# A change to a kernel

A Trainium2 kernel in Tile. Each change is traced through the code before it is run; then its result is given, and at the end why.

## The inputs

From the reference program:

~~~python
D_MODEL = 2048
BATCH = 1
SEQ = 256
DEPTH = 1
GRID_W = 64
WIN_H = 8
WIN_W = 16
Q_BLOCK = 128
HEAD_DIM = 128
NA_WIDTH = D_MODEL // 2
NA_HEADS = NA_WIDTH // HEAD_DIM
SSM_WIDTH = D_MODEL // 4
SSM_CH = 16
SSM_GROUPS = SSM_WIDTH // SSM_CH
SSM_STATE = 64
MEM_WIDTH = D_MODEL // 4
MEM_HEADS = 4
MEM_HEAD_DIM = MEM_WIDTH // MEM_HEADS
N_MEM = 256
MIX_WIDTH = NA_WIDTH + SSM_WIDTH + MEM_WIDTH
IN_WIDTH = 3 * NA_WIDTH + SSM_WIDTH + MEM_WIDTH
D_FF = 4 * D_MODEL
EPS = 1e-6
DT_MIN = 1e-3
DT_MAX = 1e-1
LAM_RE_MAX = -1e-4
kernel_name = "hybrid_natten_s5_memory_block"
_first_inputs = setup_inputs
_narrow_inputs = setup_inputs
~~~

The reference program's inputs, by name, type and shape:

~~~text
x: float32 [1, 256, 2048]
mem: float32 [1, 256, 2048]
norm_mix_pre: float32 [1, 2048]
w_in: float32 [1, 2048, 4096]
na_rpb: float32 [1, 8, 15, 31]
ssm_lam_re: float32 [1, 2, 32, 64]
ssm_lam_im: float32 [1, 2, 32, 64]
ssm_log_dt: float32 [1, 2, 32]
ssm_b_re: float32 [1, 2, 32, 64, 16]
ssm_b_im: float32 [1, 2, 32, 64, 16]
ssm_c_re: float32 [1, 2, 32, 16, 64]
ssm_c_im: float32 [1, 2, 32, 16, 64]
ssm_d: float32 [1, 32, 16]
w_glu: float32 [1, 512, 512]
b_glu: float32 [1, 512]
mem_norm: float32 [1, 2048]
w_mem_kv: float32 [1, 2048, 1024]
out_norm_na: float32 [1, 1024]
out_norm_ssm: float32 [1, 512]
out_norm_mem: float32 [1, 512]
w_out: float32 [1, 2048, 2048]
norm_mix_post: float32 [1, 2048]
norm_mlp_pre: float32 [1, 2048]
w_ff1: float32 [1, 2048, 8192]
w_ff2: float32 [1, 8192, 2048]
norm_mlp_post: float32 [1, 2048]
~~~

## The kernel

This version passes the check below. Parts that the changes do not touch are left out, as marked.

~~~python
import math
from contextlib import ExitStack
import numpy as np
import concourse.bass as bass
import concourse.tile as tile
from concourse import mybir
from concourse._compat import with_exitstack
from concourse.masks import make_identity
F32 = mybir.dt.float32
F32R = mybir.dt.float32r
I32 = mybir.dt.int32
AF = mybir.ActivationFunctionType
ALU = mybir.AluOpType
AX = mybir.AxisListType
PSUM = bass.MemoryType.PSUM
S = 256
D = 2048
KT = D // 128
DFF = 4 * D
GRID_W = 64
WIN_H = 8
WIN_W = 16
NAH = 8
MEMH = 4
EPS = 1e-6
LAM_RE_MAX = -1e-4
NB = S // 4
LEV = 6
SCALE = 128 ** -0.5
MASKED = -3.0e38
CH = 8
G1 = 6
HALF = DFF // 2 // 128
LASTK = 12
MARGIN = 200.0
MARGIN1 = 1200.0
NORM_ACT = 0
SH_V = 1e9
SH_G = 500.0
BACK_V, BACK_G, BACK_A = 2600.0, 4000.0, 2200.0
WARM0, WARM1 = 7, 10
GLU_AT = 1
V_PRE, V_MEM, V_NA, V_SSM, V_MO, V_POST, V_MLP, V_BGLU, V_D, NV = 0, 16, 32, 40, 44, 48, 64, 80, 84, 88
def plan():
    p = []
    def k_outer(m, cols, rows=KT):
        for k in range(rows):
            p.extend((m, k, c) for c in cols)
    def out_outer(m, cols, ks):
        for c in cols:
            p.extend((m, k, c) for k in ks)
    k_outer("w_in", list(range(24, 28)) + list(range(28, 32)))
    k_outer("w_mem_kv", range(8), KT - 2)
    for cols in (range(4), range(4, 8)):
        for k in range(KT - 2, KT):
            p.extend(("w_mem_kv", k, c) for c in cols)
    for g in range(2):
        k_outer("w_in", range(16 + 4 * g, 20 + 4 * g))
# ... lines 59 to 78 left out
def stream(mats):
    p = plan()
    out = np.empty((len(p) // CH, 128, CH, 128), np.float32)
    flat = {n: w.reshape(w.shape[0] // 128, 128, w.shape[1] // 128, 128) for n, w in mats.items()}
    for i, (m, k, c) in enumerate(p):
        out[i // CH, :, i % CH, :] = flat[m][k, :, c, :]
    return out.reshape(len(p) // CH, 128, CH * 128)
@with_exitstack
def hybrid_kernel(ctx: ExitStack, tc: tile.TileContext, A: dict, out: bass.AP, dbg=None):
    nc = tc.nc
    ctx.enter_context(tc.manual_schedule())
    mult, add, sub = ALU.mult, ALU.add, ALU.subtract
    clk = dict(V=0.0, G=0.0, A=0.0, E=0.0)
    chain = [None, 0.0]
    def book(e, cost):
        t = max(clk[e], clk["E"])
        if chain[0] is not None and chain[0] != e:
            t = max(t, chain[1])
        clk[e] = t + cost
        if chain[0] is not None:
            chain[:] = [e, t + cost + MARGIN]
    class Engine:
        def __init__(self, e, raw):
            self.e, self.raw = e, raw
# ... lines 103 to 129 left out
    V, G, ACT, PE = (Engine(e, r) for e, r in zip("VGAE", (nc.vector, nc.gpsimd, nc.scalar, nc.tensor)))
    const = ctx.enter_context(tc.tile_pool(name="const", bufs=1))
    wpool = ctx.enter_context(tc.tile_pool(name="wpool", bufs=3))
    small = ctx.enter_context(tc.tile_pool(name="small", bufs=4))
    ps = ctx.enter_context(tc.tile_pool(name="ps", bufs=1, space=PSUM))
    def acc():
        return ps.tile([128, 512], F32, name="acc", tag="bank", bufs=6)
    def att():
        return ps.tile([128, 512], F32, name="att", tag="bank", bufs=6)
    def big():
        return ps.tile([128, 1024], F32, name="big", tag="big", bufs=1)
    def tt(eng, o, a, b, op):
        eng.tensor_tensor(o, a, b, op=op)
    def stt(o, a, s, b, op0, op1):
        V.scalar_tensor_tensor(o, a, s, b, op0=op0, op1=op1)
    def ts(o, a, s1, op0, s2=None, op1=None, eng=None):
        if op1 is None:
            (eng or V).tensor_scalar(o, a, s1, None, op0=op0)
        else:
            (eng or V).tensor_scalar(o, a, s1, s2, op0=op0, op1=op1)
    def act(o, i, f=AF.Copy, **kw):
        ACT.activation(o, i, f, **kw)
    def split(h, l, src, g):
        act(h, src, AF.Copy, scale=g)
        stt(l, src, g, h.bitcast(F32), mult, sub)
    BD2 = const.tile([128, 2, 7, 128], F32, name="BD2")
    V.memset(BD2.rearrange("p a b c -> p (a b c)"), 0.0)
    BD = BD2[:, 0]
    vecs = const.tile([128, NV], F32, name="vecs")
    nc.scalar.dma_start(vecs, A["vecs"])
    dummy = small.tile([128, 2], F32, name="dummy", bufs=1)
    act(dummy, BD[:, 0, 0:2], AF.Exp)
    lam = const.tile([128, 3, 32], F32, name="lam")
    nc.scalar.dma_start(lam, A["lam"])
    def keep_warm(p, n):
        for _ in range(n):
            PE.matmul(p[:, 0:128], BD[:, 0, :], BD[:, 1, :], start=True, stop=True, skip_group_check=True)
    keep_warm(acc(), WARM0)
    ident = const.tile([128, 128], F32, name="ident")
    make_identity(nc, ident)
    ones = const.tile([128, 2], F32, name="ones")
    G.memset(ones, 1.0)
    mhalf = const.tile([128, 2], F32, name="mhalf")
    G.memset(mhalf, -0.5)
    pmask = const.tile([128, 2], F32, name="pmask")
    V.tensor_reduce(pmask, ident.rearrange("p (a j c) -> p j a c", a=4, j=2), axis=AX.XY, op=add)
    def col(base, i=0):
        return vecs[:, base + i:base + i + 1]
    tasks = []
    BACK = dict(V=BACK_V, G=BACK_G, A=BACK_A)
    def spawn(gen, pri=1, uses="VA", after=None):
        i = sum(1 for t in tasks if t[0] <= pri)
        tasks.insert(i, [pri, gen, clk[after] + MARGIN + MARGIN1 if after else clk["E"], uses])
        return gen
    def live(gen):
        return any(t[1] is gen for t in tasks)
    def step(t):
        chain[:] = ["", clk["E"]]
        try:
            more = next(t[1])
            t[2] = clk["E"] if more or not chain[0] else chain[1] + (MARGIN1 if t[0] <= 1 else 0.0)
        except StopIteration:
            tasks[:] = [u for u in tasks if u is not t]
            more = False
        chain[0] = None
        return more
    def tick():
        for t in list(tasks):
            more = t[2] <= clk["E"]
            while more and all(clk[e] - clk["E"] < BACK[e] for e in t[3]):
                more = step(t)
    def drain(g):
        while live(g):
            me = next(t for t in tasks if t[1] is g)
            was = dict(clk)
            clk["E"] = max(clk["E"], me[2])
            step(me)
            if clk == was:
                for t in list(tasks):
                    if t is not me:
                        step(t)
                if clk == was:
                    clk["E"] += 500.0
    def after(ns):
        t = clk["E"] + ns
        while clk["E"] < t:
            yield
    def wait_for(g):
        while live(g):
            yield
    wsrc = A["w"]
    NCHUNK = wsrc.shape[0]
    AHEAD, PREF = 2, 3
# ... lines 223 to 233 left out
    def cuts(c):
        return [0, 256, 512, CH * 128] if c == 0 else [0, CH * 128]
    def w_dma(upto):
        while W.nd <= min(upto, NCHUNK - 1):
            c = W.nd
            for f in before_dma.pop(c, ()):
                f()
            W.raw[c] = wpool.tile([128, CH * 128], F32, name="wraw", tag="wraw", bufs=3)
            for a, b in zip(cuts(c), cuts(c)[1:]):
                nc.sync.dma_start(W.raw[c][:, a:b], wsrc[c][:, a:b])
            W.nd += 1
    def conv_high(c):
        w_dma(c)
        for f in before_conv.pop(c, ()):
            f()
        keep = LASTK // 2 if c >= NCHUNK - LASTK // 2 else 0
        W.con[c] = tuple((hold[0] if keep else wpool).tile([128, CH * 128], F32R, name=n, tag=n, bufs=keep or 3)
                         for n in ("wh", "wl"))
        if c:
            act(W.con[c][0], W.raw[c])
    def conv_low(c):
        h, l = W.con[c]
        r = W.raw.pop(c)
        for a, b in zip(cuts(c), cuts(c)[1:]):
            if c == 0:
                act(h[:, a:b], r[:, a:b])
            tt(V, l[:, a:b], r[:, a:b], h[:, a:b].bitcast(F32), sub)
        W.end[c] = max(clk["A"], clk["V"])
        w_dma(c + PREF)
    def w_conv(upto):
        while W.nv <= min(upto, NCHUNK - 1):
            conv_high(W.nv)
            conv_low(W.nv)
            W.nv += 1
# ... lines 268 to 283 left out
    def mm3(o, wh, wl, xh, xl, start, stop):
        PE.matmul(o, wh, xh, start=start, stop=False, skip_group_check=True)
        PE.matmul(o, wh, xl, start=False, stop=False, skip_group_check=True)
        PE.matmul(o, wl, xh, start=False, stop=stop, skip_group_check=True)
    def mm_tok(o, fh, fl, wh, wl, start, stop):
        PE.matmul(o, fh, wh, start=start, stop=False, skip_group_check=True)
        PE.matmul(o, fh, wl, start=False, stop=False, skip_group_check=True)
        PE.matmul(o, fl, wh, start=False, stop=stop, skip_group_check=True)
    def rms(srcs, inv, name, bank=att, bcast=True, root=None, copy=True):
        v = small.tile([128, 2], F32, name="rv", tag="rv")
# ... lines 294 to 303 left out
        r = const.tile([128, 2], F32, name="rs_" + name)
# ... lines 305 to 316 left out
        b = const.tile([128, 256], F32, name="rb_" + name, tag="rb", bufs=3)
# ... lines 318 to 320 left out
    def run(g):
        while True:
            try:
                next(g)
            except StopIteration as e:
                return e.value
    def rsqrt(r, v):
        h = small.tile([128, 2], I32, name="rh", tag="rh")
        y = small.tile([128, 2], F32, name="ry", tag="ry")
        t = small.tile([128, 2], F32, name="rt", tag="rt")
        ts(h, v.bitcast(I32), 1, ALU.logical_shift_right)
        ts(y.bitcast(I32), h, -1.0, mult, 1597463007.0, add)
        ts(v, v, 0.5, mult)
        for i in range(3):
            tt(V, t, y, y, mult)
            stt(t, t, 1.0 if i < 2 else -1.0, v, mult, mult)
            stt(r if i == 2 else y, t, -1.5 if i < 2 else 1.5, y, add, mult)
    def rsqrt_pool(r, v):
        n = v.shape[1]
        y = small.tile([128, 2], F32, name="ry", tag="ry")[:, 0:n]
        t = small.tile([128, 2], F32, name="rt", tag="rt")[:, 0:n]
        tt(G, y, v, mhalf[:, 0:n], ALU.pow)
        tt(V, t, y, y, mult)
        stt(t, t, -0.5, v, mult, mult)
        stt(r, t, 1.5, y, add, mult)
    A1 = ExitStack()
    A2 = ExitStack()
    a1 = A1.enter_context(tc.tile_pool(name="a1", bufs=1, side="left"))
    a2 = A2.enter_context(tc.tile_pool(name="a2", bufs=1, side="right"))
    xH = a1.tile([128, KT, 256], F32R, name="xH", tag="x16", bufs=2)
    xL = a1.tile([128, KT, 256], F32R, name="xL", tag="x16", bufs=2)
    xst, mst = {}, {}
    sums = {}
    def x_in(k0, k1):
        q = k0 // 8
        if q not in xst:
            xst[q] = a2.tile([128, 8, 256], F32, name="xst", tag="AB", bufs=2)
        nc.sync.dma_start(xst[q][:, k0 - 8 * q:k1 - 8 * q, :], A["xT"][:, k0:k1, :])
    def m_in(q):
        mst[q] = a1.tile([128, 4, 256], F32, name="mst", tag="xst", bufs=2)
        nc.sync.dma_start(mst[q], A["memT"][:, 4 * q:4 * q + 4, :])
    def sumsq(name, src, eng=None, **kw):
        if name not in sums:
            sums[name] = a1.tile([128, 256], F32, name="sum_" + name, tag="sums", bufs=2)
            act(sums[name], src, AF.Square, **kw)
            return
        q = a1.tile([128, 256], F32, name="sq", tag="sq", bufs=2)
        act(q, src, AF.Square, **kw)
        tt(G, sums[name], sums[name], q, add)
    def x_prep(k):
        src = xst[k // 8][:, k % 8, :]
        split(xH[:, k, :], xL[:, k, :], src, col(V_PRE, k))
    tokst, part = {}, {}
    TOK = D // 2
    def tok_in(name, i):
        tokst[name, i] = a1.tile([128, TOK], F32, name="tokst", tag="v", bufs=2)
        t, h = i // 2, i % 2
        nc.sync.dma_start(tokst[name, i], A[name][:, t, h * TOK:(h + 1) * TOK])
    def tok_sum(name, i):
        if name not in part:
            part[name] = small.tile([128, 2, 2], F32, name="part_" + name, bufs=1)
        t, h = i // 2, i % 2
        q = tokst.pop((name, i))
        act(q, q, AF.Square, accum_out=part[name][:, t, h:h + 1])
    memS = {}
    def m_prep(k):
        src = mst[k // 4][:, k % 4, :]
        m = a1.tile([128, 2, 256], F32R, name="memS", tag="asb", bufs=4)
        memS[k] = m
        split(m[:, 0, :], m[:, 1, :], src, col(V_MEM, k))
    def at(table, c, f, *a):
        table.setdefault(c, []).append(lambda: f(*a))
# ... lines 393 to 407 left out
    def t32(name):
        return const.tile([128, 32], F32, name=name)
    lr, th, lbr, lbi, cfr, cfi = (t32(n) for n in ("lr", "th", "lbr", "lbi", "cfr", "cfi"))
    pw = a2.tile([128, LEV, 3, 32], F32, name="pw")
    def s32(name):
        return small.tile([128, 32], F32, name=name, tag=name, bufs=1)
    def gs(o, a, s1, op0, s2, op1):
        lam_ops.append(lambda: ts(o, a, s1, op0, s2, op1, eng=G))
    def gt(o, a, b, op):
        lam_ops.append(lambda: tt(G, o, a, b, op))
    def horner(p, x, cs):
        gs(p, x, cs[0], mult, cs[1], add)
        for c in cs[2:]:
            gt(p, p, x, mult)
            gs(p, p, c, add, 1.0, mult)
    def nearest(k, x, f):
        gs(k, x, f, mult, 12582912.0, add)
        gs(k, k, -12582912.0, add, 1.0, mult)
    def minus(r, x, k, parts, t):
        for i, c in enumerate(parts):
            gs(t, k, -c, mult, 0.0, add)
            gt(r, x if i == 0 else r, t, add)
    def exp32(o, x):
        t, n, r = s32("t"), s32("k"), s32("r")
        ni = small.tile([128, 32], I32, name="eni", tag="eni", bufs=1)
        gs(o, x, 88.0, ALU.min, -87.0, ALU.max)
        nearest(n, o, 1.4426950408889634)
        minus(r, o, n, (0.693359375, -2.12194440054690583e-4), t)
        gs(ni, n, 127.0, add, 8388608.0, mult)
        horner(t, r, [1.0 / math.factorial(i) for i in range(7, 0, -1)] + [1.0])
        gt(o, t, ni.bitcast(F32), mult)
    lam_ops = []
    def lam_list():
        LR, LI, LD = lam[:, 0, :], lam[:, 1, :], lam[:, 2, :]
# ... lines 442 to 467 left out
        gt(t, sn, k, mult)
        gt(c, c, t, sub)
        gt(s, sn, y, mult)
        gt(t, cs, k, mult)
        gt(s, s, t, add)
        gt(lbr, mag, c, mult)
        gt(lbi, mag, s, mult)
        den, a, b = k, q, sn
        gt(den, lr, lr, mult)
        gt(t, LI, LI, mult)
        gt(den, den, t, add)
        lam_ops.append(lambda: V.reciprocal(den, den))
        gs(r, lbr, -1.0, add, 1.0, mult)
        gt(a, r, lr, mult)
        gt(b, lbi, LI, mult)
        gt(a, a, b, add)
        gt(cfr, a, den, mult)
        gt(a, lbi, lr, mult)
        gt(b, r, LI, mult)
        gt(a, a, b, sub)
        gt(cfi, a, den, mult)
        lam_ops.append(lambda: lam_done.append(1))
        pc, psn = lbr, lbi
        for l in range(-1, LEV):
            a, b = (cs, sn) if l < 0 else (pw[:, l, 2, :], pw[:, l, 1, :])
            gt(t, psn, psn, mult)
            gt(a, pc, pc, mult)
            gt(a, a, t, sub)
            gt(b, pc, psn, mult)
            gt(b, b, b, add)
            if l >= 0:
                gs(pw[:, l, 0, :], b, -1.0, mult, 0.0, add)
            pc, psn = a, b
        lam_ops.append(lambda: pw_done.append(1))
    def lam_task():
        lam_list()
        for f in lam_ops:
            f()
            if clk["G"] > clk["E"] + 1600.0:
                yield
    W0, CC, XS = {}, {}, {}
    def bcd(x, u0, n, k):
        return x[:, 8 * u0:8 * (u0 + n)][:, None, :, None].to_broadcast([128, 2, 8 * n, k])
    uT = a2.tile([128, 4, 256], F32, name="uT")
    U4 = a2.tile([128, 16, NB], F32, name="U4")
    wx = a2.tile([128, 8, 4, 2, 16], F32, name="wx")
    V.memset(wx.rearrange("p n l j b -> p (n l j b)"), 0.0)
    def prep_b(ut):
        W0[ut] = a2.tile([128, 2, 2, 4, 2, 16], F32, name="W0", tag="W0", bufs=2)
        raw = W0[ut].rearrange("p d c q j b -> p (d c q j b)")[:, 0:256]
        nc.sync.dma_start(raw, A["b"][:, ut])
        w = a2.tile([128, 2, 2, 4, 4, 16], F32, name="W", tag="W", bufs=1)
        yield from after(6000.0)
        par = a2.tile([128, 4, 2, 2, 4], F32, name="par", tag="par", bufs=1)
        for i, x in enumerate((cfr, cfi, lbr, lbi)):
            act(par[:, i], x[:, 8 * ut:8 * ut + 8].rearrange("p (d q) -> p d q", d=2)[:, :, None, :]
                .to_broadcast([128, 2, 2, 4]))
        for l in range(4):
            o = w[:, :, :, :, l, :]
            src = (w[:, :, :, :, l - 1, :].rearrange("p d c q b -> p (d c q) b") if l
                   else raw.rearrange("p (n b) -> p n b", b=16))
            r_, i_ = (par[:, 2 * min(l, 1) + i].rearrange("p d c q -> p (d c q)")[:, :, None].to_broadcast([128, 16, 16])
                      for i in range(2))
            t = a2.tile([128, 2, 2, 4, 16], F32, name="pt", tag="pt", bufs=1)
            tt(V, t.rearrange("p d c q b -> p (d c q) b"), src, i_, mult)
            tt(V, o.rearrange("p d c q b -> p (d c q) b"), src, r_, mult)
            tt(V, o[:, :, 0], o[:, :, 0], t[:, :, 1], sub)
            tt(V, o[:, :, 1], o[:, :, 1], t[:, :, 0], add)
            yield True
        yield
        act(W0[ut].rearrange("p d c q j b -> p (d c q) j b"),
            w[:, :, :, :, 0, :].rearrange("p d c q b -> p (d c q) b")[:, :, None, :].to_broadcast([128, 16, 2, 16]))
        w0_done.add(ut)
        wt = a2.tile([128, 2, 2, 4, 128], F32, name="W1T", tag="W1T", bufs=1)
        for d in range(2):
            for j in range(2):
                h = slice(64 * j, 64 * j + 64)
                act(wx[h, :, ::-1 if d == 0 else 1, j, :], w[h, d].rearrange("p c q l b -> p (c q) l b"))
            yield
            for c in range(2):
                p = att()
                for q in range(4):
                    PE.transpose(p[:, q * 128:(q + 1) * 128], wx[:, 4 * c + q].rearrange("p l j b -> p (l j b)"), ident)
                act(wt[:, d, c].rearrange("p q m -> p (q m)"), p)
            yield
        yield from until(lambda: ssm_done)
        if ut % 2 == 0:
            XS[ut // 2] = a2.tile([128, 2, 16, NB], F32, name="XS", tag="AB", bufs=2)
        for d in range(2):
            p = att()
            X = p.rearrange("p (c q m) -> p c q m", c=2, q=4)
            for c in range(2):
                for q in range(4):
                    PE.matmul(X[:, c, q, :], wt[:, d, c, q, :], U4[:, 4 * ut + q, :], start=True, stop=True,
                              skip_group_check=True)
            c0 = 8 * (ut % 2) + 4 * d
            o = XS[ut // 2][:, :, c0:c0 + 4, :]
            act(o[:, :, :, ::-1] if d else o, X)
            yield
        xs_done.add(ut)
    def prep_c(ut):
        cc = CC[ut] = a2.tile([128, 4, 2, 8, 32], F32, name="CC", tag="CC", bufs=2)
        nc.sync.dma_start(cc[:, 0], A["c"][:, ut])
        yield from after(6000.0)
        act(cc[:, 0, 1], cc[:, 0, 1], AF.Copy, scale=-1.0)
        for l in range(1, 4):
            C, L = cc[:, l - 1], cc[:, l]
            t = a2.tile([128, 2, 8, 32], F32, name="ps", tag="ps", bufs=1)
            tt(G, t, C, bcd(lbi, ut, 1, 32), mult)
            tt(G, L, C, bcd(lbr, ut, 1, 32), mult)
            tt(G, L[:, 0], L[:, 0], t[:, 1], add)
            tt(G, L[:, 1], L[:, 1], t[:, 0], sub)
            yield True
        yield
    def k0(ut):
        p = att()
        cc = CC[ut]
        for d in range(2):
            for q in range(4):
                for c in range(2):
                    PE.matmul(p[32 * q:32 * q + 32, 96 * d:96 * d + 96],
                              W0[ut][:, d, c, q].rearrange("p j b -> p (j b)"),
                              cc[:, 0:3, c, 4 * d + q, :], start=(c == 0), stop=(c == 1), skip_group_check=True,
                              tile_position=(0, 32 * q))
        BD = BD2[:, ut % 2]
        for q in range(4):
            r = slice(32 * q, 32 * q + 32)
            for j in range(2):
                act(BD[r, 0:6, 32 * q + 16 * j:32 * q + 16 * j + 16],
                    p[r, 0:192].rearrange("p (a b) -> p a b", a=6)[:, :, 16 * j:16 * j + 16], AF.Copy,
                    scale=pmask[r, j:j + 1])
        yield
        tt(V, BD[:, 6, :], BD[:, 0, :], BD[:, 3, :], add)
        stt(BD[:, 0:7:3, :], ident[:, None, :].to_broadcast([128, 3, 128]), col(V_D, ut), BD[:, 0:7:3, :], mult, add)
    def tree(g):
        X = XS[g]
        cols = slice(16 * g, 16 * g + 16)
        for up, l in [(1, l) for l in range(LEV)] + [(0, l) for l in range(LEV - 2, -1, -1)]:
            h = 1 << l
            d0 = 2 * h - 1 if up else 3 * h - 1
            n = len(range(d0, NB, 2 * h))
            dst, src = X[:, :, :, d0::2 * h], X[:, :, :, d0 - h:NB - h:2 * h]
            t = a2.tile([128, 2, 16, NB // 2], F32, name="ps", tag="ps", bufs=1)[:, :, :, 0:n]
            tt(G, t, src[:, ::-1], pw[:, l, 0:2, cols][:, :, :, None].to_broadcast([128, 2, 16, n]), mult)
            tt(G, dst, dst, t, add)
            tt(G, t, src, pw[:, l, 2, cols][:, None, :, None].to_broadcast([128, 2, 16, n]), mult)
            tt(G, dst, dst, t, add)
            yield True
        yield
    yg = uT
    yHL = {}
    def ssm_out(ut):
        p = att()
        BD = BD2[:, ut % 2]
        for n, (m, i, k, o) in enumerate(((6, 1, 2, 1), (0, 0, 1, 0), (3, 3, 1, 3), (1, 0, 2, 1), (4, 2, 2, 1),
                                          (2, 0, 1, 2), (5, 3, 1, 1))):
            PE.matmul(p[:, o * NB:(o + k) * NB], BD[:, m, :], uT[:, ut, i * NB:(i + k) * NB], start=(n == 0),
                      stop=False, skip_group_check=True)
        H = XS[ut // 2]
        for i in range(4):
            for d in range(2):
                l = (i + 1) % 4 if d == 0 else (4 - i) % 4
                for c in range(2):
                    for q in range(4):
                        h = H[:, c, 8 * (ut % 2) + 4 * d + q, :]
                        if d == 0:
                            o0, h = (1, h[:, 0:NB - 1]) if l else (0, h)
                        else:
                            o0, h = (0, h[:, NB - 2::-1]) if l else (0, h[:, ::-1])
                        n = NB - 1 if l else NB
                        PE.matmul(p[32 * q:32 * q + 32, i * NB + o0:i * NB + o0 + n], CC[ut][:, l, c, 4 * d + q, :],
                                  h, start=False, stop=(i == 3 and d == 1 and c == 1), skip_group_check=True,
                                  tile_position=(0, 32 * q))
        y = yg[:, ut, :]
        t = a2.tile([128, 256], F32, name="gt", tag="gt", bufs=1)
        act(y, p[:, 0:256])
        act(t, p[:, 0:256], AF.Square)
        out_done.add(ut)
        yield
        ts(t, t, 0.044715, mult, 1.0, add, eng=G)
        tt(G, t, t, y, mult)
        act(t, t, AF.Tanh, scale=math.sqrt(2.0 / math.pi))
        yield
        stt(yg[:, ut, :], t, 1.0, y, add, mult)
        if dbg:
            dbg(f"y{ut}", y)
        yield
    ssm_done = []
    prepc, k0s, trees, out_done, w0_done, xs_done = (set() for _ in range(6))
    lam_done, pw_done = [], []
    def until(f):
        while not f():
            yield
    def prep_task():
        yield from until(lambda: lam_done)
        for ut in range(4):
            yield from until(lambda: ut < 2 or ut - 2 in k0s)
            yield from prep_b(ut)
    def pool_task():
        for g in range(2):
            for ut in (2 * g, 2 * g + 1):
                yield from until(lambda: ut < 2 or ut - 2 in out_done)
                yield from prep_c(ut)
                prepc.add(ut)
            yield from until(lambda: pw_done and 2 * g in xs_done and 2 * g + 1 in xs_done)
            yield from tree(g)
            trees.add(g)
    def k0_task():
        for ut in range(4):
            yield from until(lambda: ut in prepc and ut in w0_done and (ut < 2 or ut - 2 in out_done))
            yield from k0(ut)
            k0s.add(ut)
            yield
    def ssm_task():
        for ut in range(4):
            yield from until(lambda: ut // 2 in trees and ut in k0s)
            yield from ssm_out(ut)
        yield from ssm_fin()
    def ssm_fin():
        yHL["H"] = a2.tile([128, 4, 256], F32R, name="yH", tag="AB", bufs=2)
        yHL["L"] = a2.tile([128, 4, 256], F32R, name="yL", tag="AB", bufs=2)
        half = const.tile([128, 1], F32, name="half")
        V.memset(half, 0.5)
        for ut in range(4):
            split(yHL["H"][:, ut, :], yHL["L"][:, ut, :], yg[:, ut, :], half)
            yield True
    def att_task(qk, vt, bias, hl, name, gcol):
# ... lines 695 to 699 left out
        P = a1.tile([128, 2, 256], F32, name="P", tag="asb", bufs=4)
        Pf = P.rearrange("p a b -> p (a b)")
        if bias is None:
            ts(Pf, p, -SCALE, mult)
        else:
            stt(Pf, p, -SCALE, bias.rearrange("p a b -> p (a b)"), mult, sub)
        mn = small.tile([128, 2], F32, name="mn", tag="mn")
        sm = small.tile([128, 2], F32, name="sm", tag="sm")
        V.tensor_reduce(mn, P, axis=AX.X, op=ALU.min)
        for t in range(2):
            act(P[:, t, :], P[:, t, :], AF.Exp, bias=mn[:, t:t + 1], scale=-1.0, accum_out=sm[:, t:t + 1])
        yield
        V.reciprocal(sm, sm)
        for t in range(2):
            if NORM_ACT:
                act(P[:, t, :], P[:, t, :], AF.Copy, scale=sm[:, t:t + 1])
            else:
                ts(P[:, t, :], P[:, t, :], sm[:, t:t + 1], mult)
        yield
        p = att()
        for kt in range(2):
            for t in range(2):
                PE.transpose(p[:, kt * 256 + t * 128:kt * 256 + (t + 1) * 128], P[:, t, kt * 128:(kt + 1) * 128],
                             ident)
        PT = a1.tile([128, 2, 256], F32, name="PT", tag="asb", bufs=4)
        act(PT.rearrange("p a b -> p (a b)"), p)
        yield
        p = att()
        for kt in range(2):
            PE.matmul(p[:, 0:256], vt[:, kt, :], PT[:, kt, :], start=(kt == 0), stop=(kt == 1),
                      skip_group_check=True)
        if gcol is None:
            act(hl, p[:, 0:256])
        else:
            split(hl[0], hl[1], p[:, 0:256], gcol)
        sumsq(name, p[:, 0:256])
        yield
    def first():
        yield from lam_task()
        spawn(pool_task(), 4, "G")
    spawn(first(), 2, "G")
    spawn(prep_task(), 3, "VA")
    spawn(k0_task(), 3, "VA")
    st = spawn(ssm_task(), 5, "GA")
    st_rx = {}
    def rx_task():
        st_rx["t"], st_rx["b"] = yield from rms(part["xt"], 1.0 / D, "x")
    pu = big()
    pq = [att(), att()]
    def g0out(o):
        return pu[:, o * 256:(o + 1) * 256] if o < 4 else pq[(o - 4) // 2][:, (o % 2) * 256:(o % 2) * 256 + 256]
    for k in range(KT):
        if k == 13:
            rx = spawn(rx_task(), pri=1)
        for o in range(8):
            wh, wl = take(1)
            mm3(g0out(o), wh, wl, xH[:, k, :], xL[:, k, :], start=(k == 0 and o % 2 == 0), stop=(k == KT - 1))
    qkm = a1.tile([128, MEMH, 2, 256], F32, name="qkm")
    drain(rx)
    def g0_evac():
        b = st_rx["b"]
        tt(V, uT, pu.rearrange("p (a b) -> p a b", a=4), b[:, None, :].to_broadcast([128, 4, 256]), mult)
        for j in range(2):
            tt(V, qkm[:, 2 * j:2 * j + 2, 0, :], pq[j].rearrange("p (a b) -> p a b", a=2),
               b[:, None, :].to_broadcast([128, 2, 256]), mult)
        yield
        for q in range(4):
            for i in range(4):
                o = U4[32 * i:32 * i + 32, q:16:4, :]
                s = uT[32 * q:32 * q + 32, :, i * NB:(i + 1) * NB]
                if i % 2:
                    act(o, s)
                else:
                    V.tensor_copy(o, s)
            if q == 1:
                yield
        ssm_done.append(1)
        if dbg:
            dbg("uT", uT.rearrange("p a b -> p (a b)"))
        yield
    ge = spawn(g0_evac(), pri=1)
    def rm_task():
        st_rx["mt"], st_rx["mb"] = yield from rms(part["mt"], 1.0 / D, "m")
    pk = [acc(), acc()]
    pv = [acc(), acc()]
    def mem_k(k):
        for o in range(4):
            wh, wl = take(1)
            m = memS[k]
            mm3(pk[o // 2][:, (o % 2) * 256:(o % 2) * 256 + 256], wh, wl, m[:, 0, :], m[:, 1, :],
                start=(k == 0 and o % 2 == 0), stop=(k == KT - 1))
    def mem_v(k):
        wh, wl = take(4)
        m = memS[k]
        for t in range(2):
            s = slice(t * 128, (t + 1) * 128)
            mm_tok(pv[t], m[:, 0, s], m[:, 1, s], wh, wl, start=(k == 0), stop=(k == KT - 1))
    for k in range(KT):
        if k == 12:
            rm = spawn(rm_task(), pri=1)
        if k < KT - 2:
            mem_k(k)
# ... lines 802 to 808 left out
    mixm = a1.tile([128, 2, MEMH, 256], F32R, name="mixm", tag="mix")
    yna = a1.tile([128, NAH, 256], F32, name="yna")
    rsX, rbX = st_rx["t"], st_rx["b"]
    memt = []
    vm = a1.tile([128, 2, 512], F32, name="v", tag="v", bufs=2)
    for j in range(2):
        tt(V, qkm[:, 2 * j:2 * j + 2, 1, :], pk[j].rearrange("p (a b) -> p a b", a=2),
           st_rx["mb"][:, None, :].to_broadcast([128, 2, 256]), mult)
    for t in range(2):
        act(vm[:, t, :], pv[t], AF.Copy, scale=st_rx["mt"][:, t:t + 1])
    def mem_task():
        for h in range(MEMH):
            yield from att_task(qkm[:, h], vm[:, :, h * 128:(h + 1) * 128], None, (mixm[:, 0, h, :], mixm[:, 1, h, :]),
                                "mo", col(V_MO, h))
        st_rx["mo"], _ = yield from rms([sums["mo"]], 1.0 / 512, "mo", bcast=False)
    mt = spawn(mem_task(), pri=1, after="V")
    naT = []
    biasT = {}
    def load_bias(h):
        biasT[h] = a1.tile([128, 2, 256], F32, name="bias", tag="xst", bufs=2)
        nc.sync.dma_start(biasT[h], A["bias"][h])
    for g in range(2):
        pv2 = [acc(), acc()]
        for k in range(KT):
            wh, wl = take(4)
            for t in range(2):
                s = slice(t * 128, (t + 1) * 128)
                mm_tok(pv2[t], xH[:, k, s], xL[:, k, s], wh, wl, start=(k == 0), stop=(k == KT - 1))
        vt = a1.tile([128, 2, 512], F32, name="v", tag="v", bufs=2)
        for t in range(2):
            act(vt[:, t, :], pv2[t], AF.Copy, scale=rsX[:, t:t + 1])
        for h in range(4 * g, 4 * g + 4):
            load_bias(h)
# ... lines 842 to 847 left out
            qk = a1.tile([128, 2, 256], F32, name="qk", tag="qk", bufs=2)
            tt(V, qk, pp.rearrange("p (a b) -> p a b", a=2), rbX[:, None, :].to_broadcast([128, 2, 256]), mult)
            hh = h % 4
            naT.append(spawn(att_task(qk, vt[:, :, hh * 128:(hh + 1) * 128], biasT[h], yna[:, h, :], "na", None),
                             pri=1, after="V"))
    drain(mt)
    acc1 = a1.tile([128, 2, D], F32, name="acc1", tag="x16", bufs=2)
    mixn = a1.tile([128, 2, NAH, 256], F32R, name="mixn", tag="x16", bufs=2)
    def na_fin():
        for h in range(NAH):
            yield from wait_for(naT[h])
            split(mixn[:, 0, h, :], mixn[:, 1, h, :], yna[:, h, :], col(V_NA, h))
            yield
    def na_rms():
        yield from wait_for(nf)
        st_rx["na"], _ = yield from rms([sums["na"]], 1.0 / 1024, "na", bcast=False)
    nf = spawn(na_fin(), pri=1)
    nr = spawn(na_rms(), pri=1)
    def out_group(mh, ml, n):
        po = [acc(), acc()]
        for k in range(n):
            wh, wl = take(4)
            for t in range(2):
                s = slice(t * 128, (t + 1) * 128)
                mm_tok(po[t], mh[:, k, s], ml[:, k, s], wh, wl, start=(k == 0), stop=(k == n - 1))
        return po
    def quarter(o):
        return slice(o * 512, (o + 1) * 512)
# ... lines 876 to 881 left out
    def glu():
# ... lines 883 to 889 left out
        def fin():
            hb = const.tile([128, 4], F32, name="hb")
            ts(hb, vecs[:, V_BGLU:V_BGLU + 4], 0.5, mult)
            g4 = const.tile([128, 4], F32, name="g4")
            ts(g4, vecs[:, V_SSM:V_SSM + 4], 0.25, mult)
            m = a1.tile([128, 2, 4, 256], F32R, name="mixs", tag="mix")
            mixs["H"], mixs["L"] = m[:, 0], m[:, 1]
            for o in range(4):
                t = a2.tile([128, 256], F32, name="gt", tag="gt", bufs=1)
# ... lines 899 to 907 left out
        return spawn(fin(), pri=0)
    def post1(o, po):
        yield from wait_for(nr)
        for t in range(2):
            a = acc1[:, t, quarter(o)]
            stt(a, po[t], st_rx["na"][:, t:t + 1], a, mult, add)
        yield
# ... lines 915 to 926 left out
    x1 = X1.enter_context(tc.tile_pool(name="xp", bufs=1, side="right")).tile([128, 2, D], F32, name="x1")
    def load_x1(o, t):
        nc.sync.dma_start(x1[:, t, quarter(o)], A["xt"][:, t, quarter(o)])
# ... lines 930 to 935 left out
    s1 = small.tile([128, 2, 4], F32, name="s1", bufs=1)
    gpost = {}
    def load_post(o):
        gpost[o] = a1.tile([128, 512], F32, name="gpost", tag="xst", bufs=2)
        nc.sync.dma_start(gpost[o], A["post"][:, quarter(o)].to_broadcast([128, 512]))
    for o in range(2):
        load_post(o)
    r1, v1 = (small.tile([128, 2], F32, name=n, bufs=1) for n in ("r1", "v1"))
    def evac2(t, c, p):
        a = acc1[:, t, c]
        stt(a, p, st_rx["s"][:, t:t + 1], a, mult, add)
    def square2(t, c, total):
        a = acc1[:, t, c]
        q = a1.tile([128, 512], F32, name="sq2", tag="asb", bufs=4)[:, c.start % 512:(c.stop - 1) % 512 + 1]
        act(q, a, AF.Square, accum_out=total)
    def post2(o, po):
        for t in range(2):
            evac2(t, quarter(o), po[t])
        yield
        for t in range(2):
            square2(t, quarter(o), s1[:, t, o:o + 1])
            a = acc1[:, t, quarter(o)]
            tt(G, a, a, gpost[o], mult)
        if o < 2:
            load_post(o + 2)
        yield
    pt = []
# ... lines 963 to 965 left out
    W.cap = W.cur + 2
    ws = [take(4) for _ in range(4)]
    sx = small.tile([128, 1], F32, name="sx", bufs=1)
    parts = ((0, slice(1536, 2048), s1[:, 0, 3:4]), (1, slice(1536, 1792), s1[:, 1, 3:4]), (1, slice(1792, 2048), sx))
    pl = []
    for t, c, _ in parts:
# ... lines 972 to 983 left out
    first = W.nv
    conv_high(first)
    V.tensor_reduce(v1, s1, axis=AX.X, op=add)
# ... lines 987 to 992 left out
    B = ExitStack()
    bp = B.enter_context(tc.tile_pool(name="bp", bufs=1, side="right"))
    hs = bp.tile([128, KT, 2, 256], F32R, name="hs")
    hT = {}
    def x1_part(c):
        for t in range(2):
            if c.stop <= 256:
                stt(x1[:, t, c], acc1[:, t, c], r1[:, t:t + 1], x1[:, t, c], mult, add)
            else:
                act(acc1[:, t, c], acc1[:, t, c], AF.Copy, scale=r1[:, t:t + 1])
                tt(G, x1[:, t, c], x1[:, t, c], acc1[:, t, c], add)
    def h_turn(k):
        p = att()
        for t in range(2):
            PE.transpose(p[:, t * 128:(t + 1) * 128], x1[:, t, k * 128:(k + 1) * 128], ident)
        hT[k] = p
    def h_high(k):
        act(hs[:, k, 0, :], hT[k][:, 0:256], AF.Copy, scale=col(V_MLP, k))
    def h_low(k):
        stt(hs[:, k, 1, :], hT[k][:, 0:256], col(V_MLP, k), hs[:, k, 0, :].bitcast(F32), mult, sub)
    def h_prep(k):
        h_turn(k)
        h_high(k)
        h_low(k)
    def ff1(p, wh, wl, k, start, stop):
        PE.matmul(p[:, 0:512], wh, hs[:, k].rearrange("p a b -> p (a b)"), start=start, stop=False,
                  skip_group_check=True)
        PE.matmul(p[:, 256:512], wl, hs[:, k, 0, :], start=False, stop=stop, skip_group_check=True)
# ... lines 1021 to 1031 left out
    W.cap = NCHUNK
# ... lines 1033 to 1056 left out
    C = ExitStack()
    cp = C.enter_context(tc.tile_pool(name="cp", bufs=1, side="left"))
    fH = cp.tile([128, HALF, 256], F32R, name="fH", tag="fH")
    fL = cp.tile([128, HALF, 256], F32R, name="fL", tag="fL")
    facc = cp.tile([128, 2, D], F32, name="facc")
    g3t = {}
    def load_g3(o):
        g3t[o] = cp.tile([128, 512], F32, name="g3", tag="g3", bufs=2)
        nc.sync.dma_start(g3t[o], A["g3"][:, o * 512:(o + 1) * 512].to_broadcast([128, 512]))
    fs = small.tile([128, 2, 4], F32, name="fs", bufs=1)
    def f_evac(p, o):
        r, f = (cp.tile([128, 512], F32, name=n, tag=n, bufs=2)[:, 0:256] for n in ("fr", "ff"))
        act(r, p[:, 0:256])
        tt(V, r, r, p[:, 256:512], add)
        stt(f, r, 0.0, r, ALU.max, mult)
        yield
        act(fH[:, o, :], f)
        tt(V, fL[:, o, :], f, fH[:, o, :].bitcast(F32), sub)
    def g1_evac():
        for o in range(G1):
            yield from f_evac(pg[o], o)
            yield
    s3 = small.tile([128, 2, 4], F32, name="s3", bufs=1)
    def x1_task():
        for o in range(4):
            for t in range(2):
                q = cp.tile([128, 512], F32, name="ff", tag="ff", bufs=2)
                act(q, x1[:, t, quarter(o)], AF.Square, accum_out=s3[:, t, o:o + 1])
            yield
        V.tensor_reduce(vb, s3, axis=AX.X, op=add)
        ts(vb, vb, 1.0 / D, mult, EPS, add)
        rsqrt_pool(rt, vb)
    rt, r22, r24, vb, v, y, tn, r = (small.tile([128, 2], F32, name=n, bufs=1)
                                 for n in ("rt2", "r22", "r24", "vb", "fv", "fy", "ft", "fr2"))
    def fin_pre():
        load_g3(3)
        tt(V, r22, rt, rt, mult)
        stt(r24, r22, 1.0 / D, r22, mult, mult)
        V.tensor_reduce(vb, fs[:, :, 0:3], axis=AX.X, op=add)
        tt(V, vb, vb, r24, mult)
        ts(vb, vb, EPS, add)
    def fin(t, p):
        s = slice(t, t + 1)
        f, q = (cp.tile([128, 512], F32, name=n, tag=n, bufs=2) for n in ("fr", "ff"))
        act(q, p, AF.Square, accum_out=fs[:, t, 3:4])
# ... lines 1102 to 1108 left out
        c = slice(512, 1024)
        act(facc[:, t, c], facc[:, t, c], AF.Copy, scale=r[:, s])
        tt(G, facc[:, t, c], facc[:, t, c], x1[:, t, c], add)
        for o in (0, 2, 3, 1):
            c = slice(o * 512, (o + 1) * 512)
            if o != 1:
                stt(facc[:, t, c], facc[:, t, c] if o < 3 else f, r[:, s], x1[:, t, c], mult, add)
            nc.sync.dma_start(out[t, :, c], facc[:, t, c])
    fe = []
    ge = spawn(g1_evac(), 2)
    for half in range(2):
        o0 = G1 if half == 0 else 0
        for o in range(o0, HALF):
# ... lines 1122 to 1126 left out
            for k in range(KT):
                wh, wl = take(1)
                ff1(pp, wh, wl, k, k == 0, k == KT - 1)
            fe.append(spawn(f_evac(pp, o), 1))
        drain(fe[-1])
        if half == 0:
            xt = spawn(x1_task(), 3, "VA")
        else:
            drain(xt)
            B.close()
            E = ExitStack()
            hold.append(E.enter_context(tc.tile_pool(name="hp", bufs=1, side="right")))
        for o in range(4):
# ... lines 1140 to 1147 left out
            held = {}
            s0, s1 = o < 3 or half == 0, o < 3 or half == 1
            for k in range(HALF):
                wh, wl = take(4)
                for t in range(2):
                    if t == 1 and half == 1 and o == 3 and k >= HALF - LASTK:
                        held[k] = wh, wl
                        continue
                    s = slice(t * 128, (t + 1) * 128)
                    mm_tok(po[t], fH[:, k, s], fL[:, k, s], wh, wl, start=(s0 and k == 0), stop=(s1 and k == HALF - 1))
            c = slice(o * 512, (o + 1) * 512)
            if half == 1 and o < 3:
                load_g3(o)
# ... lines 1161 to 1165 left out
            if o < 3:
                for t in range(2):
                    if half == 0:
                        act(facc[:, t, c], po[t])
                    else:
                        tt(V, facc[:, t, c], po[t], facc[:, t, c], add)
                        q = cp.tile([128, 512], F32, name="ff", tag="ff", bufs=2)
                        act(q, facc[:, t, c], AF.Square, accum_out=fs[:, t, o:o + 1])
                        tt(G, facc[:, t, c], facc[:, t, c], g3t[o][:, :], mult)
        if half == 0:
            fH = cp.tile([128, HALF, 256], F32R, name="fH", tag="fH")
            fL = cp.tile([128, HALF, 256], F32R, name="fL", tag="fL")
# ... lines 1178 to 1180 left out
PERM = np.concatenate([np.arange(i, S, 4) for i in range(4)])
def arrange(inputs):
    I = {k: np.asarray(v) for k, v in inputs.items()}
    f = lambda n: I[n][0]
    def fmajor(a):
        return np.ascontiguousarray(a.T.reshape(KT, 128, a.shape[0]).transpose(1, 0, 2))
    def cols(v):
        return v.reshape(-1, 128).T
    A = {}
    A["w"] = stream({n: f(n) for n in ("w_in", "w_mem_kv", "w_glu", "w_out", "w_ff1", "w_ff2")})
    A["xT"] = fmajor(I["x"][0][PERM])
    A["memT"] = fmajor(I["mem"][0])
    A["vecs"] = np.ascontiguousarray(np.concatenate(
        [cols(f(n)) for n in ("norm_mix_pre", "mem_norm", "out_norm_na", "out_norm_ssm", "out_norm_mem",
                              "norm_mix_post", "norm_mlp_pre", "b_glu")] + [cols(f("ssm_d").reshape(-1))], axis=1))
    A["xt"] = np.ascontiguousarray(I["x"][0][PERM].reshape(2, 128, D).transpose(1, 0, 2))
    A["mt"] = np.ascontiguousarray(I["mem"][0].reshape(2, 128, D).transpose(1, 0, 2))
    A["post"] = np.ascontiguousarray(f("norm_mix_post").reshape(1, D))
    A["g3"] = np.ascontiguousarray(f("norm_mlp_post").reshape(1, D))
    def per_state(v):
        return v.reshape(2, 4, 4, 2, 64).transpose(3, 4, 1, 0, 2).reshape(128, 32)
    ldt = np.broadcast_to(f("ssm_log_dt")[:, :, None], (2, 32, 64))
    A["lam"] = np.ascontiguousarray(np.stack([per_state(f("ssm_lam_re")), per_state(f("ssm_lam_im")), per_state(ldt)],
                                             axis=1))
    def blocks(re, im, axis):
        return np.stack([a.reshape(2, 4, 4, 2, 64, 16).transpose(3, 4, 1, 0, 2, 5).reshape(128, 4, 2, 4, 16)
                         for a in (re, im)], axis=axis)
    A["b"] = np.ascontiguousarray(blocks(f("ssm_b_re"), f("ssm_b_im"), 3).reshape(128, 4, 256))
    c = blocks(f("ssm_c_re").transpose(0, 1, 3, 2), f("ssm_c_im").transpose(0, 1, 3, 2), 2).reshape(128, 4, 2, 8, 16)
    A["c"] = np.zeros((128, 4, 2, 8, 32), np.float32)
    for j in range(2):
        A["c"][64 * j:64 * j + 64, ..., 16 * j:16 * j + 16] = c[64 * j:64 * j + 64]
    rows = S // GRID_W
    kh, kw = min(WIN_H, rows), WIN_W
    t = np.arange(S)
    r, c = t // GRID_W, t % GRID_W
    r0, c0 = np.clip(r - kh // 2, 0, rows - kh), np.clip(c - kw // 2, 0, GRID_W - kw)
    inside = ((r[None] >= r0[:, None]) & (r[None] < r0[:, None] + kh)
              & (c[None] >= c0[:, None]) & (c[None] < c0[:, None] + kw))
    dr = np.clip(r[None] - r[:, None] + WIN_H - 1, 0, 2 * WIN_H - 2)
    dc = np.clip(c[None] - c[:, None] + WIN_W - 1, 0, 2 * WIN_W - 2)
    b = np.where(inside[None], f("na_rpb")[:, dr, dc], np.float32(MASKED))
    b = b[:, PERM][:, :, PERM].reshape(NAH, 2, 128, S).transpose(0, 2, 1, 3)
    A["bias"] = np.ascontiguousarray(b.astype(np.float32, copy=False))
    return A
def kernel(**inputs):
# ... lines 1227 to 1230 left out
    A = {k[3:-5]: nc.dram_tensor(k, v.shape, mybir.dt.from_np(v.dtype), kind="ExternalInput").ap()
         for k, v in arrays.items()}
    out = nc.dram_tensor("out_0_dram", (2, 128, D), F32, kind="ExternalOutput").ap()
    with tile.TileContext(nc) as tc:
        hybrid_kernel(tc, A, out)
    r = run_bass_kernel_spmd(nc, [arrays], core_ids=[0])
    y = np.asarray(r.results[0]["out_0_dram"])
    return np.ascontiguousarray(y.reshape(4, NB, D).transpose(1, 0, 2)).reshape(1, S, D)
~~~

## The check

Each version is built for the chip and then run in the instruction-level simulator with its race detector on. The run must end, and the outputs must be finite and agree with the reference within bounds. A version can fail by a data race, a semaphore race, a deadlock, NaN or inf, wrong values, a read of memory that it has not written, or a refusal by the build. The simulator fills memory that was never written with NaN and refuses most reads of bytes that still belong to an earlier tile. Tile gives a tile its slot at its first write; tiles of one tag take their slots in the order in which the code first writes them, while other ready work may be reordered; a deadlock over slots is found when the kernel is built.

## Change 1, to the kernel above

~~~diff
--- before.py
+++ after.py
@@ -34,7 +34,6 @@
 LASTK = 12
 MARGIN = 200.0
 MARGIN1 = 1200.0
-NORM_ACT = 0
 SH_V = 1e9
 SH_G = 500.0
 BACK_V, BACK_G, BACK_A = 2600.0, 4000.0, 2200.0
@@ -152,7 +151,7 @@
     def split(h, l, src, g):
         act(h, src, AF.Copy, scale=g)
         stt(l, src, g, h.bitcast(F32), mult, sub)
-    BD2 = const.tile([128, 2, 7, 128], F32, name="BD2")
+    BD2 = const.tile([128, 2, 6, 128], F32, name="BD2")
     V.memset(BD2.rearrange("p a b c -> p (a b c)"), 0.0)
     BD = BD2[:, 0]
     vecs = const.tile([128, NV], F32, name="vecs")
@@ -565,19 +564,27 @@
             act(o[:, :, :, ::-1] if d else o, X)
             yield
         xs_done.add(ut)
+    CCs = [a2.tile([128, 64, 32], F32, name="CC", tag=f"CC{i}") for i in range(2)]
+    for t in CCs:
+        G.memset(t.rearrange("p n b -> p (n b)"), 0.0)
     def prep_c(ut):
-        cc = CC[ut] = a2.tile([128, 4, 2, 8, 32], F32, name="CC", tag="CC", bufs=2)
-        nc.sync.dma_start(cc[:, 0], A["c"][:, ut])
+        cw = a2.tile([128, 4, 2, 8, 16], F32, name="Cw", tag="W", bufs=1)
+        nc.sync.dma_start(cw[:, 0], A["c"][:, ut])
         yield from after(6000.0)
-        act(cc[:, 0, 1], cc[:, 0, 1], AF.Copy, scale=-1.0)
+        act(cw[:, 0, 1], cw[:, 0, 1], AF.Copy, scale=-1.0)
         for l in range(1, 4):
-            C, L = cc[:, l - 1], cc[:, l]
-            t = a2.tile([128, 2, 8, 32], F32, name="ps", tag="ps", bufs=1)
-            tt(G, t, C, bcd(lbi, ut, 1, 32), mult)
-            tt(G, L, C, bcd(lbr, ut, 1, 32), mult)
-            tt(G, L[:, 0], L[:, 0], t[:, 1], add)
-            tt(G, L[:, 1], L[:, 1], t[:, 0], sub)
+            C, L = cw[:, l - 1], cw[:, l]
+            t = a2.tile([128, 2, 8, 16], F32, name="pt", tag="pt", bufs=1)
+            tt(V, t, C, bcd(lbi, ut, 1, 16), mult)
+            tt(V, L, C, bcd(lbr, ut, 1, 16), mult)
+            tt(V, L[:, 0], L[:, 0], t[:, 1], add)
+            tt(V, L[:, 1], L[:, 1], t[:, 0], sub)
             yield True
+        yield
+        for j in range(2):
+            h = slice(64 * j, 64 * j + 64)
+            act(CCs[ut % 2][h, :, 16 * j:16 * j + 16], cw[h].rearrange("p l c q b -> p (l c q) b"))
+        CC[ut] = CCs[ut % 2].rearrange("p (l c q) b -> p l c q b", l=4, c=2)
         yield
     def k0(ut):
         p = att()
@@ -597,8 +604,6 @@
                     p[r, 0:192].rearrange("p (a b) -> p a b", a=6)[:, :, 16 * j:16 * j + 16], AF.Copy,
                     scale=pmask[r, j:j + 1])
         yield
-        tt(V, BD[:, 6, :], BD[:, 0, :], BD[:, 3, :], add)
-        stt(BD[:, 0:7:3, :], ident[:, None, :].to_broadcast([128, 3, 128]), col(V_D, ut), BD[:, 0:7:3, :], mult, add)
     def tree(g):
         X = XS[g]
         cols = slice(16 * g, 16 * g + 16)
@@ -608,10 +613,10 @@
             n = len(range(d0, NB, 2 * h))
             dst, src = X[:, :, :, d0::2 * h], X[:, :, :, d0 - h:NB - h:2 * h]
             t = a2.tile([128, 2, 16, NB // 2], F32, name="ps", tag="ps", bufs=1)[:, :, :, 0:n]
-            tt(G, t, src[:, ::-1], pw[:, l, 0:2, cols][:, :, :, None].to_broadcast([128, 2, 16, n]), mult)
-            tt(G, dst, dst, t, add)
-            tt(G, t, src, pw[:, l, 2, cols][:, None, :, None].to_broadcast([128, 2, 16, n]), mult)
-            tt(G, dst, dst, t, add)
+            tt(V, t, src[:, ::-1], pw[:, l, 0:2, cols][:, :, :, None].to_broadcast([128, 2, 16, n]), mult)
+            tt(V, dst, dst, t, add)
+            tt(V, t, src, pw[:, l, 2, cols][:, None, :, None].to_broadcast([128, 2, 16, n]), mult)
+            tt(V, dst, dst, t, add)
             yield True
         yield
     yg = uT
@@ -619,8 +624,8 @@
     def ssm_out(ut):
         p = att()
         BD = BD2[:, ut % 2]
-        for n, (m, i, k, o) in enumerate(((6, 1, 2, 1), (0, 0, 1, 0), (3, 3, 1, 3), (1, 0, 2, 1), (4, 2, 2, 1),
-                                          (2, 0, 1, 2), (5, 3, 1, 1))):
+        for n, (m, i, k, o) in enumerate(((0, 0, 3, 0), (3, 1, 3, 1), (1, 0, 2, 1), (4, 2, 2, 1), (2, 0, 1, 2),
+                                          (5, 3, 1, 1))):
             PE.matmul(p[:, o * NB:(o + k) * NB], BD[:, m, :], uT[:, ut, i * NB:(i + k) * NB], start=(n == 0),
                       stop=False, skip_group_check=True)
         H = XS[ut // 2]
@@ -640,8 +645,8 @@
                                   tile_position=(0, 32 * q))
         y = yg[:, ut, :]
         t = a2.tile([128, 256], F32, name="gt", tag="gt", bufs=1)
-        act(y, p[:, 0:256])
-        act(t, p[:, 0:256], AF.Square)
+        stt(y, y, col(V_D, ut), p[:, 0:256], mult, add)
+        act(t, y, AF.Square)
         out_done.add(ut)
         yield
         ts(t, t, 0.044715, mult, 1.0, add, eng=G)
@@ -660,15 +665,14 @@
             yield
     def prep_task():
         yield from until(lambda: lam_done)
-        for ut in range(4):
-            yield from until(lambda: ut < 2 or ut - 2 in k0s)
-            yield from prep_b(ut)
-    def pool_task():
+        for f, ut in ((prep_b, 0), (prep_c, 0), (prep_b, 1), (prep_c, 1), (prep_b, 2), (prep_b, 3), (prep_c, 2),
+                      (prep_c, 3)):
+            yield from until(lambda: ut < 2 or ut - 2 in (k0s if f is prep_b else out_done))
+            yield from f(ut)
+            if f is prep_c:
+                prepc.add(ut)
+    def tree_task():
         for g in range(2):
-            for ut in (2 * g, 2 * g + 1):
-                yield from until(lambda: ut < 2 or ut - 2 in out_done)
-                yield from prep_c(ut)
-                prepc.add(ut)
             yield from until(lambda: pw_done and 2 * g in xs_done and 2 * g + 1 in xs_done)
             yield from tree(g)
             trees.add(g)
@@ -677,7 +681,6 @@
             yield from until(lambda: ut in prepc and ut in w0_done and (ut < 2 or ut - 2 in out_done))
             yield from k0(ut)
             k0s.add(ut)
-            yield
     def ssm_task():
         for ut in range(4):
             yield from until(lambda: ut // 2 in trees and ut in k0s)
@@ -711,10 +714,7 @@
         yield
         V.reciprocal(sm, sm)
         for t in range(2):
-            if NORM_ACT:
-                act(P[:, t, :], P[:, t, :], AF.Copy, scale=sm[:, t:t + 1])
-            else:
-                ts(P[:, t, :], P[:, t, :], sm[:, t:t + 1], mult)
+            act(P[:, t, :], P[:, t, :], AF.Copy, scale=sm[:, t:t + 1])
         yield
         p = att()
         for kt in range(2):
@@ -734,12 +734,10 @@
             split(hl[0], hl[1], p[:, 0:256], gcol)
         sumsq(name, p[:, 0:256])
         yield
-    def first():
-        yield from lam_task()
-        spawn(pool_task(), 4, "G")
-    spawn(first(), 2, "G")
+    spawn(lam_task(), 2, "G")
     spawn(prep_task(), 3, "VA")
     spawn(k0_task(), 3, "VA")
+    spawn(tree_task(), 4, "V")
     st = spawn(ssm_task(), 5, "GA")
     st_rx = {}
     def rx_task():
@@ -767,10 +765,7 @@
             for i in range(4):
                 o = U4[32 * i:32 * i + 32, q:16:4, :]
                 s = uT[32 * q:32 * q + 32, :, i * NB:(i + 1) * NB]
-                if i % 2:
-                    act(o, s)
-                else:
-                    V.tensor_copy(o, s)
+                act(o, s)
             if q == 1:
                 yield
         ssm_done.append(1)
@@ -1207,9 +1202,7 @@
                          for a in (re, im)], axis=axis)
     A["b"] = np.ascontiguousarray(blocks(f("ssm_b_re"), f("ssm_b_im"), 3).reshape(128, 4, 256))
     c = blocks(f("ssm_c_re").transpose(0, 1, 3, 2), f("ssm_c_im").transpose(0, 1, 3, 2), 2).reshape(128, 4, 2, 8, 16)
-    A["c"] = np.zeros((128, 4, 2, 8, 32), np.float32)
-    for j in range(2):
-        A["c"][64 * j:64 * j + 64, ..., 16 * j:16 * j + 16] = c[64 * j:64 * j + 64]
+    A["c"] = np.ascontiguousarray(c)
     rows = S // GRID_W
     kh, kw = min(WIN_H, rows), WIN_W
     t = np.arange(S)
~~~

### Trace

**Step 1, the hunks in order.**
- `NORM_ACT` goes, together with its branch in `att_task`; `P` is now normalised by `act(..., scale=sm)`.
- `BD2` shrinks from 7 to 6 matrices per half.
- `CCs`: two `[128, 64, 32]` tiles, tags `CC0` and `CC1`, zeroed on G. `prep_c` works in `cw` (tag `W`) and temp `pt`, on V, then ACT copies into `CCs[ut % 2]`.
- `k0` drops the sum matrix and the D diagonal.
- `tree` moves from G to V.
- `ssm_out`: six matmuls instead of seven; D is applied in `stt(y, y, col(V_D, ut), p...)`, and the square reads `y`.
- Tasks: `prep_task` interleaves `prep_b` and `prep_c`; `tree_task` replaces `pool_task`; `first` goes; `k0_task` loses a `yield`.
- The U4 copies are all on ACT.
- `A["c"]` is now 16 wide, without zero padding.

**Step 2, BD2.** Does anything still index matrix 6? `keep_warm` uses 0 and 1, `dummy` uses 0, `k0` writes `BD[r, 0:6, ...]`, and `ssm_out` names m in {0,3,1,4,2,5}. The two lines that used `6` and `0:7:3` are deleted. On the second use of a half (ut=2), the diagonal blocks are rewritten: q=0..3, j=0,1 cover columns 32q to 32q+31 of rows 32q to 32q+31, and the rest stays zero from the memset. No stale term survives.

**Step 3, shapes in prep_c.** `blocks(...).reshape(128, 4, 2, 8, 16)` gives `A["c"][:, ut]` as `[128, 2, 8, 16]`, matching `cw[:, 0]`. `bcd(lbi, ut, 1, 16)` is `[128, 2, 8, 16]`. For l=1: C is `cw[:, 0]`, written by the DMA with its imaginary half negated in place; L is `cw[:, 1]`, written whole by the second product before the add and sub. l=3 writes `cw[:, 3]`. All four levels are written before the copies read them. The recurrence equals the old one on the non-zero columns, and the old zero columns stayed zero.

The copy for j=1 writes partitions 64..127, columns 16..31, from `cw[64:128]` viewed as `(l c q) b` = 64 x 16. The other half-columns are zero from `G.memset`, which is issued where `CCs` is created, before any task. `CC[ut]` re-splits 64 as l=4, c=2, q=8, so `cc[:, 0:3, c, 4*d+q, :]` has the same strides as before. No unwritten byte is read.

**Step 4, space and slots.** `CC0` + `CC1` are 2 x 8192 B, the same as the old `CC` with two bufs. `cw` is 1024 floats, equal to `w` (2·2·4·4·16). The new `pt` is 256 floats, equal to the old one. `ps` keeps the tree's 1024 floats. `BD2` shrinks by 1024 B. Nothing grows.

Tag `W` has one slot. Can a `cw` first write wait for a `w` whose readers come later? `w`'s last readers are the `wx` copies at d=1, inside `prep_b(ut)`, and `prep_task` runs each generator to its end before the next. `cw`'s last readers are the two `CCs` copies before the final `yield`. The next `w` is first written in the following `prep_b`. Every release precedes the next first write; the same holds for `pt`. The DMA into `cw` may hold the sync queue for those copies, but their inputs are issued before it.

**Step 5, the task graph.** Sequence b0, c0, b1, c1, b2, b3, c2, c3. Does any guard close a loop?
- b0, c0, b1, c1 have no ut-2 guard; inside b0, `ssm_done` comes from `g0_evac`.
- k0(0) needs prepc 0 and w0 0; b2 needs k0(0); b3 needs k0(1), which needs prepc 1. All are available.
- tree(0) needs xs 0 and 1, ready after b1. ssm_out(0) needs tree 0 and k0(0).
- c2 needs out_done 0, c3 needs out_done 1; neither depends on c2 or later. k0(2) follows c2, tree(1) needs xs 2 and 3 from b3, ssm_out(2) follows.

No cycle. `until`'s lambda closes over `f` and `ut`, which do not change while it is polled. `AB` first writes remain xst, XS[0], XS[1], yH, yL; `ssm_fin` runs after all four `ssm_out`.

**Step 6, rewriting a CCs buffer.** ut=2 overwrites `CCs[0]`, read by k0(0) and ssm_out(0). The guard requires `0 in out_done`, which is set after ssm_out(0)'s matmuls have been issued, and k0(0) precedes that. Tile then orders the write behind those reads as accesses to one tile.

**Step 7, lam inputs.** `prep_c` may now run while `lam_task` is still producing `pw`. It reads only `lbr` and `lbi`; these are written before `lam_done` is appended, and the power loop only reads them (`pc, psn = lbr, lbi`). `tree` still waits on `pw_done`.

**Step 8, ssm_out sums and bits.** NB=64. Old contributions: out 0 gets BD0·u0; out 1 and 2 get (BD0+BD3)·u; out 3 gets BD3·u3. New: `(0,0,3,0)` puts BD0·u0..u2 on outs 0..2; `(3,1,3,1)` puts BD3·u1..u3 on outs 1..3. Identical, and the remaining four are unchanged.

Flags: the first matmul starts over columns 0..191 on all 128 partitions. The Trainium skill (PSUM) states that such a start clears the bits of the whole bank on the quadrants written, and that a later matmul overwrites where the bit is clear. So columns 64..191 add, and 192..255, cleared, are overwritten on first touch. All 256 columns are covered before `stt` reads them.

**Step 9, the D term.** Does `y` still hold u when `stt` reads it? `yg = uT`, and `uT[:, ut]` is first overwritten by this very `stt`; the U4 copies and the matmuls reading it are issued earlier. The result is u·D + p per channel partition, the same as the removed diagonal (row = column = channel). The operands are one PSUM tensor, one SBUF tensor and an SBUF `[P,1]` scalar; the skill's limit of one PSUM tensor input on VectorE is kept. The in-place output has an identical pattern. `act(t, y, AF.Square)` follows as a tracked read.

**Step 10, the tree on V.** For l=0: d0=1, n=32; for l=5: d0=63, n=1; on the way down at l=4: d0=47, n=1, source column 31. Slices match. The patterns have three free dims, `[2, 16, n]`; `prep_b`'s `o[:, :, 0]` on V has three as well, and the skill names three 3-D patterns for tensor_tensor. The reversed component axis is a backward step; the skill (SBUF) reports a backward step on VectorE reads as measured. Both inputs start at partition 0, so the different-quadrant hazard does not arise. `t` is rewritten after its reader on the same engine, with Tile's waits.

**Step 11, remaining places.** The U4 copies on ACT with i=0,2 start at partitions 0 or 64, of the same kind as the odd copies; q=0..3 still cover all 16 columns. `P` scaled on ACT uses a `[128,1]` scale, computed by `V.reciprocal` before. `k0` remains a generator through its closing `yield`. `first` is reassigned later as an integer only. Whether a left-out line still names `NORM_ACT` cannot be seen; both printed uses go.

**Step 12, weighing.** No fault was found. The riskiest new access is `stt(y, y, col(V_D, ut), p[:, 0:256], mult, add)`, which depends on `y` still holding u; `yg = uT` and the earlier issue of all readers close it. Next is the reuse of `CCs[ut % 2]`, closed by the `out_done` guard in `prep_task`. The forecast is that the version passes, with the left-out lines as the remaining doubt.

Verdict before the run: it passes the check (chance of passing: 91 in 100).

### Result

The version passed the check.

## Why change 1 passed

A near version deadlocked:

~~~text
DeadlockException: Deadlock detected!
Tile CC_116 (needed by I-118, InstMemset from kernel.py::127) is waiting for a slot of tag 'CC' (without tag= or offset=, a tile's tag is its name) of pool 'a2' (bufs=1); all of that tag's slots are held by CC_115.
Tile wraw_691 (needed by I-692, InstDMACopy from kernel.py::242) is waiting for a slot of tag 'wraw' (without tag= or offset=, a tile's tag is its name) of pool 'wpool' (bufs=3); all of that tag's slots are held by wraw_572, wraw_612, wraw_652.
If the tiles on a line above must be live at the same time, raise bufs= for their tag or give some of them another tag.
  line 1227, in kernel: with tile.TileContext(nc) as tc:
~~~

From that version to this one:

~~~diff
--- before.py
+++ after.py
@@ -565,5 +565,5 @@
             yield
         xs_done.add(ut)
-    CCs = [a2.tile([128, 64, 32], F32, name="CC") for _ in range(2)]
+    CCs = [a2.tile([128, 64, 32], F32, name="CC", tag=f"CC{i}") for i in range(2)]
     for t in CCs:
         G.memset(t.rearrange("p n b -> p (n b)"), 0.0)
~~~

The place that could most easily have broken is the new pair of persistent buffers, `CCs`. Both tiles are made by one comprehension in pool `a2`, which has `bufs=1`, and both stay live: the loop `for t in CCs:` zeroes each in turn, and `prep_c` later writes `CCs[ut % 2]`, which `k0` and `ssm_out` read through `CC[ut]`. Two live tiles need two slots. `tag=f"CC{i}"` gives each its own tag, so each has its own single slot.

The near version differs only in that line: `name="CC"` without a tag. Its message states that a tile's tag is then its name, that the tag has one slot, that `CC_115` holds it, and that `CC_116` waits for it at `InstMemset`, which is the second `G.memset`. `CC_115` cannot be released there, because its later accesses in `prep_c`, `k0` and `ssm_out` wait for `lbr` and `lbi`, which `lam_task` computes on G and which `manual_schedule` keeps behind that memset. The `wraw` line in the same message is likely a consequence: the weight chunks stop being consumed once the instructions behind the memset stall.

The old code had `tag="CC", bufs=2`, which held two of its four tiles at a time. The removed `bufs=2` is thus replaced by two tags of the same total size.

The trace in hindsight. Step 4 decided it: it names `CC0` and `CC1` as separate, equal in total to the old two bufs. It used that for space only and did not say that two live tiles under one tag with a single slot in `a2` would deadlock, so the riskiest point was only partly closed; step 12 ranked the `stt` on `y` first.

Step 11 says: "`first` is reassigned later as an integer only"; the code also has `first = W.nv` followed by `conv_high(first)`, so the reassignment itself is as stated and harmless; no value changes.

The pass settles the doubt about left-out uses of `NORM_ACT`, the tag `W` sharing and the task order for this build. It settles nothing about the chip.

To carry over. When a change replaces one tag with `bufs=2` by tiles created once in a comprehension and kept live, count the live tiles per tag against the tile's own `bufs=` or, where it has none, the pool's `bufs`, remembering that without `tag=` or `offset=` the tag is the name.
